# A change to a kernel

A Trainium2 kernel in Tile for eight cores. Each change is traced through the code before it is run; then its result is given, and at the end why.

## The inputs

From the reference program:

~~~python
D_MODEL = 2048
BATCH = 1
SEQ = 256
DEPTH = 1
MIX_WIDTH = D_MODEL
DN_WIDTH = MIX_WIDTH // 2
DN_HEAD_DIM = 128
DN_HEADS = DN_WIDTH // DN_HEAD_DIM
POOL_WIDTH = MIX_WIDTH - DN_WIDTH
POOL_WINDOWS = (2, 4, 8, 16)
POOL_GROUPS = len(POOL_WINDOWS)
POOL_GROUP_DIM = POOL_WIDTH // POOL_GROUPS
SHORT_CONV = 4
CHUNK = 64
D_FF = 5632
FFN_CONV = 3
EPS = 1e-6
IN_WIDTH = 4 * DN_WIDTH + 2 * DN_HEADS + POOL_WIDTH
kernel_name = "hybrid_gdn_pool_convffn"
_drawn_inputs = setup_float32
def setup_float32(seed: int = 0) -> dict:
    key = jax.random.key(0)
    ks = jax.random.split(key, 17)
    nrm = lambda k, shape, s: jax.random.normal(k, shape, dtype=jnp.float32) * s
    L = DEPTH
    dt = jnp.exp(jax.random.uniform(ks[5], (L, DN_HEADS), minval=math.log(1e-3), maxval=math.log(0.1)))
    return {
        "x": nrm(ks[0], (BATCH, SEQ, D_MODEL), 1.0),
        "norm1_w": 1.0 + nrm(ks[1], (L, D_MODEL), 0.02),
        "w_in": nrm(ks[2], (L, D_MODEL, IN_WIDTH), D_MODEL ** -0.5),
        "conv_qkv_w": nrm(ks[3], (L, SHORT_CONV, 3 * DN_WIDTH), SHORT_CONV ** -0.5),
        "a_log": jnp.log(jax.random.uniform(ks[4], (L, DN_HEADS), minval=1.0, maxval=16.0)),
        "dt_bias": dt + jnp.log(-jnp.expm1(-dt)),
        "out_norm_w": 1.0 + nrm(ks[6], (L, DN_HEAD_DIM), 0.02),
        "pool_w": nrm(ks[7], (L, POOL_GROUPS, POOL_GROUP_DIM, POOL_GROUP_DIM), POOL_GROUP_DIM ** -0.5),
        "pool_scale": 1.0 + nrm(ks[8], (L, POOL_WIDTH), 0.02),
        "w_out": nrm(ks[9], (L, MIX_WIDTH, D_MODEL), MIX_WIDTH ** -0.5),
        "norm2_w": 1.0 + nrm(ks[10], (L, D_MODEL), 0.02),
        "w_up": nrm(ks[11], (L, D_MODEL, 2 * D_FF), D_MODEL ** -0.5),
        "conv_ffn_w": nrm(ks[12], (L, FFN_CONV, 2 * D_FF), FFN_CONV ** -0.5),
        "conv_ffn_b": nrm(ks[13], (L, 2 * D_FF), 0.01),
        "w_down": nrm(ks[14], (L, D_FF, D_MODEL), D_FF ** -0.5),
        "final_norm_w": 1.0 + nrm(ks[15], (D_MODEL,), 0.02),
    }
def setup_float32(seed=0):
    import zlib
    import numpy as np
    out = dict(_drawn_inputs(seed))
    spreads = {}
    factors = {'norm1_w': 3.317,
     'out_norm_w': 24.589,
     'pool_scale': 20.493,
     'norm2_w': 13.902,
     'conv_ffn_b': 27.463,
     'final_norm_w': 7.525}
    for name, (base, spread) in spreads.items():
        noise = np.random.default_rng([zlib.crc32(name.encode()), seed]).standard_normal(out[name].shape)
        drawn = base * np.exp(spread * noise) if base else spread * noise
        out[name] = __import__('jax').numpy.asarray(drawn.astype(out[name].dtype))
    for name, factor in factors.items():
        out[name] = (out[name] * factor).astype(out[name].dtype)
    return out
def setup_inputs():
    return {k: jnp.asarray(v).astype(jnp.bfloat16) for k, v in setup_float32(0).items()}
~~~

## The kernel

This version passes the check below. Parts that the changes do not touch are left out, as marked.

~~~python
from contextlib import ExitStack
import ml_dtypes
import numpy as np
import concourse.bass as bass
from concourse import mybir
BF = mybir.dt.bfloat16
F32 = mybir.dt.float32
I32 = mybir.dt.int32
AF = mybir.ActivationFunctionType
OP = mybir.AluOpType
MUL, ADD, SUB = OP.mult, OP.add, OP.subtract
GRP = [list(range(8))]
EPS = 1e-6
# ... lines 14 to 30 left out
def kernel(tc, ins, outs):
# ... lines 32 to 36 left out
    ds = bass.ds
# ... lines 38 to 40 left out
    wk = es.enter_context(tc.sbuf_pool(name="wk", bufs=2))
# ... lines 42 to 47 left out
    def acc(shape, dt=F32):
        return pa.tile(shape, dt, name="acc", tag="acc")
    def gps(shape, dt=F32):
        return pg.tile(shape, dt, name="gps", tag="gps")
    def hold(dma, after):
        tc.add_manual_dep(dma.ins, after.ins.name,
                          mybir.DependencyInfo(mybir.DependencyClass.Sync, mybir.DependencyReason.DATA), reason="DMA turn")
    HS = [slice(0, 128), slice(128, 256)]
    R2 = range(2)
    mm, dve, act, pool = nc.tensor.matmul, nc.vector, nc.scalar, nc.gpsimd
    x, w_in = ins["x"], ins["w_in"]
    wr = w_in[0].rearrange("(k p) c -> p k c", p=128)
    idb = sb.tile([128, 128], BF, name="idb")
# ... lines 61 to 66 left out
    neg_t, neg_s = negs[:, 0, :], negs[:, 1, :]
# ... lines 68 to 90 left out
    for i in R2:
        pool.affine_select(out=upf[:, i, :], in_=upf[:, i, :], compare_op=OP.is_ge, fill=0.0, base=0, pattern=[[1, 128]], channel_multiplier=-1)
    fcw, fcb = ins["conv_ffn_w"][0], ins["conv_ffn_b"]
    tiny = [(prmB[0:2, :], ins["norm2_w"][0, ds(pid * 256, 256)].rearrange("(k p) -> k p", p=128)),
            (prmB[2:4, :], ins["pool_scale"][0, ds(grp * 256, 256)].rearrange("(k p) -> k p", p=128))]
    for gi in R2:
        tiny += [(prmB[4 + 15 * gi:19 + 15 * gi, :], fcw[:, ds(pid * 704 + 5632 * gi, 640)].rearrange("j (r c) -> j r c", c=128)),
                 (prmB[34:37, 64 * gi:64 * gi + 64], fcw[:, ds(pid * 704 + 5632 * gi + 640, 64)]),
                 (prmB[37 + 5 * gi:42 + 5 * gi, :], fcb[0, ds(pid * 704 + 5632 * gi, 640)].rearrange("(r c) -> r c", c=128)),
                 (prmB[47:48, 64 * gi:64 * gi + 64], fcb[0:1, ds(pid * 704 + 5632 * gi + 640, 64)])]
    def load_tiny():
        if tiny:
            o_, i_ = tiny.pop(0)
# ... lines 104 to 106 left out
    w_all = fr.tile([128, 4, 16, 128], BF, name="w_all")
    for kk in range(4):
        nc.sync.dma_start(out=w_all[:, 1, 4 * kk:4 * kk + 4, :], in_=wr[:, 4 * kk:4 * kk + 4, ds(1024 + pid * 128, 128)])
    cb = fr.tile([128, 3 * 128], BF, name="cb")
    nc.sync.dma_start(out=cb[:], in_=cb_d[:, :])
    def load_w(t):
        for kk in range(2):
            nc.sync.dma_start(out=w_all[:, t, 8 * kk:8 * kk + 8, :], in_=wr[:, 8 * kk:8 * kk + 8, ds(1024 * t + pid * 128, 128)])
# ... lines 115 to 117 left out
    w_u = fr.tile([128, 16, 256], BF, name="w_u")
    for kk in range(2):
        nc.sync.dma_start(out=w_u[:, 8 * kk:8 * kk + 8, :], in_=wr[:, 8 * kk:8 * kk + 8, ds(4112 + grp * 256, 256)])
        load_tiny()
    pmat = fr.tile([128, 2, 128], BF, name="pmat")
    nc.sync.dma_start(out=pmat[:], in_=pw_d[ds(pid, 1)].rearrange("g p a t -> (g p) a t"))
    w_p = fr.tile([128, 2, 256], BF, name="w_p")
    nc.sync.dma_start(out=w_p[:], in_=ins["pool_w"][0, ds(grp, 1)].rearrange("g (a p) d -> p (g a) d", p=128))
    load_w(3)
    while tiny:
        load_tiny()
    onw = fr.tile([128, 128], BF, name="onw")
    nc.sync.dma_start(out=onw[:], in_=ins["out_norm_w"][0:1, :].to_broadcast([128, 128]))
    xs = fr.tile([128, 2, 256], BF, name="xs")
    nc.sync.dma_start(out=xs[:], in_=x[0, :, ds(pid * 256, 256)].rearrange("(h p) c -> p h c", p=128))
    w_o = fr.tile([128, 16, 256], BF, name="w_o")
    for kk in (1, 0):
        nc.sync.dma_start(out=w_o[:, 8 * kk:8 * kk + 8, :],
                          in_=ins["w_out"][0, 1024 * kk:1024 * kk + 1024, ds(pid * 256, 256)].rearrange("(k p) c -> p k c", p=128))
    wu = sb.tile([128, 16, 1408], BF, name="wu")
    wur = ins["w_up"][0].rearrange("(k p) c -> p k c", p=128)
    wu_dma = []
    for lo, n in ((0, 256), (256, 256), (512, 192)):
        for gi in R2:
            for kk in range(4):
                wu_dma.append(nc.sync.dma_start(out=wu[:, 4 * kk:4 * kk + 4, 704 * gi + lo:704 * gi + lo + n],
                                                in_=wur[:, 4 * kk:4 * kk + 4, ds(5632 * gi + pid * 704 + lo, n)]))
    wd = sb.tile([128, 8, 5, 256], BF, name="wd")
    wdr = ins["w_down"][0]
    wd_dma = []
    for s in range(5):
        for a in R2:
            wd_dma.append(nc.sync.dma_start(
                out=wd[:, 4 * a:4 * a + 4, s, :],
                in_=wdr.rearrange("(r f) c -> f r c", r=8)[128 * s:128 * s + 128, 4 * a:4 * a + 4, ds(pid * 256, 256)]))
    wd5 = sb.tile([128, 4, 256], BF, name="wd5")
    for r in range(8):
        nc.sync.dma_start(out=wd5[16 * r:16 * r + 16, :, :],
                          in_=wdr[704 * r + 640:704 * r + 704, ds(pid * 256, 256)].rearrange("(j p) c -> p j c", p=16))
    fnw = sb.tile([128, 256], BF, name="fnw")
    nc.sync.dma_start(out=fnw[:], in_=ins["final_norm_w"][ds(pid * 256, 256)].unsqueeze(0).to_broadcast([128, 256]))
# ... lines 159 to 163 left out
    onesb = sb.tile([128, 128], BF, name="onesb")
    onesf = sb.tile([128, 128], F32, name="onesf")
    dummy = sb.tile([128, 1], F32, name="dummy")
    idf = sb.tile([128, 128], F32, name="idf")
    lvl = [cb[:, 128 * i:128 * i + 128] for i in range(3)]
    pc = fr.tile([128, 28], F32, name="pc")
    n1c = pc[:, 0:16]
    diag = fr.tile([128, 8, 128], BF, name="diag")
    eh2 = [sb.tile([128, 16, 128], BF, name=f"eh2{h}") for h in R2]
    ess = [sb.tile([8, 128], F32, name=f"ess{h}") for h in R2]
    ead = [fr.tile([128, 8, 128], BF, name=f"ead{h}") for h in R2]
    eap = fr.tile([128, 8, 256], BF, name="eap")
    ss1 = fr.tile([128, 2], F32, name="ss1")
    rstd1 = fr.tile([128, 2], F32, name="rstd1")
    xT = fr.tile([128, 16, 256], BF, name="xT")
    r1bc = fr.tile([128, 256], F32, name="r1bc")
    cols = sb.tile([128, 12, 2], F32, name="cols")
    _b, g, t0, _t, gc, ngc, ktl, egc, t1, rb, bl, e0 = (cols[:, i, :] for i in range(12))
    adf = fr.tile([128, 2], F32, name="adf")
    raw = fr.tile([128, 3, 260], BF, name="raw")
    s2 = fr.tile([128, 3, 256], BF, name="s2")
    sq_, sk_, sv_ = (s2[:, t, :] for t in range(3))
    ssq = fr.tile([128, 2, 2], F32, name="ssq")
    D = [fr.tile([128, 128], F32, name=f"D{h}") for h in R2]
    DT = [fr.tile([128, 128], F32, name=f"DT{h}") for h in R2]
    cvq = fr.tile([128, 256], F32, name="cvq")
    egrow = fr.tile([128, 128], F32, name="egrow")
    gb = [fr.tile([128, 128], F32, name=f"gb{h}") for h in R2]
    pcb = sb.tile([128, 48], F32, name="pcb")
# ... lines 193 to 197 left out
    dve.memset(epsc, EPS)
    dve.memset(phalf2[:], 0.5)
    dve.memset(epsrow[:], 4 * EPS)
    dve.memset(onesb[:], 1.0)
# ... lines 202 to 204 left out
    pp = gps([128, 16], BF)
    nc.tensor.transpose(pp[:], nrm1[:], idb[0:16, 0:16])
    dve.tensor_copy(n1c, pp[:])
    dve.tensor_copy(idf[:], idb[:])
    def transpose_x(h, kk):
        pt = (gps if kk % 2 else acc)([128, 4, 128], BF)
        for k in range(4):
            nc.tensor.transpose(pt[:, k, :], x_sb[:, h, (kk * 4 + k) * 128:(kk * 4 + k + 1) * 128], idb[:])
        dve.tensor_tensor(out=xT[:, kk * 4:kk * 4 + 4, HS[h]], in0=pt[:],
                          in1=n1c[:, kk * 4:kk * 4 + 4].unsqueeze(2).to_broadcast([128, 4, 128]), op=MUL)
    def square_x(h):
        act.activation(eh2[h][:].rearrange("p k t -> p (k t)"), x_sb[:, h, :], AF.Square, accum_out=ss1[:, h:h + 1])
    def warm(n):
        p = gps([128, 128])
        for i in range(n):
            mm(p[:], idb[:], idb[:], start=(i == 0), stop=(i == n - 1))
# ... lines 221 to 227 stand in the diff
        for k in range(16):
            mm(pb[:].rearrange("p t h -> p (t h)"), xT[:, k, HS[h]], w_ba[:, k, :], start=(k == 0), stop=(k == 15))
        pbs.append(pb)
    square_x(0)
    square_x(1)
    for h in R2:
        for kk in range(4):
            transpose_x(h, kk)
            if (h, kk) == (1, 2):
                dve.tensor_scalar(ss1[:], ss1[:], 1.0 / 2048, EPS, op0=MUL, op1=ADD)
        if h == 0:
            warm(2)
    pool.tensor_tensor(out=rstd1[:], in0=ss1[:], in1=mhalf2, op=OP.pow)
    pt_ = gps([128, 12], BF)
    nc.tensor.transpose(pt_[:], taps[:], idb[0:12, 0:12])
    logits(0)
    logits(1)
    pk = [acc([128, 128]) for _ in R2]
    def proj_k(h, lo, hi):
# ... lines 247 to 259 stand in the diff
        dg = wk.tile([128, 128], F32, name="dg")
        dve.tensor_scalar(dg[:], idf[:], rstd1[:, h:h + 1], None, op0=MUL)
        dgs.append(dg)
    for h in R2:
        dve.tensor_scalar(bl[:, h:h + 1], pbs[h][:, 0, ds(vpid, 1)], rstd1[:, h:h + 1], None, op0=MUL)
    nbeta = cols[:, 3, :]
    proj_k(0, 0, 8)
    rps = gps([128, 256])
    for h in R2:
        mm(rps[:, HS[h]], onesf[:], dgs[h][:], start=True, stop=True)
    act.activation(g, e0, AF.Ln, bias=onec)
    dve.tensor_copy(r1bc[:], rps[:])
    proj_k(0, 8, 16)
    proj_k(1, 0, 6)
    act.activation(t0, bl, AF.Tanh, scale=0.5)
    dve.scalar_tensor_tensor(g, t1, 0.0, g, op0=OP.max, op1=ADD)
    dve.tensor_scalar(g, g, adf[:, 0:1], -1.0, op0=MUL, op1=MUL)
    dve.tensor_tensor(out=raw[:, 1, 3:131], in0=pk[0][:], in1=r1bc[:, HS[0]], op=MUL)
    dve.tensor_scalar(gb[0][:], onesf[:], g[:, 0:1], None, op0=MUL)
    dve.tensor_scalar(nbeta, t0, 1.0, -0.5, op0=ADD, op1=MUL)
    pgc_ = []
    def cumsum():
# ... lines 282 to 292 stand in the diff
        mm(p[:], upf[:, 0, :], gb[h][:], start=False, stop=False)
        mm(p[:], idb[:], neg_s, start=False, stop=True)
        act.activation(D[h][:], p[:], AF.Exp)
# ... lines 296 to 305 stand in the diff
    def conv_q():
        c = cvq
        pool.tensor_scalar(c[:], raw[:, 0, 0:256], pc[:, 16:17], 0.0, op0=MUL, op1=ADD)
        for j in range(1, 4):
            tp = wk.tile([128, 256], F32, name="tapq")
            pool.tensor_scalar(tp[:], raw[:, 0, j:j + 256], pc[:, 16 + j:17 + j], 0.0, op0=MUL, op1=ADD)
            pool.tensor_tensor(out=c[:], in0=c[:], in1=tp[:], op=ADD)
    def conv_v():
        cur["cv"] = acc([128, 256])
        for j in range(4):
            mm(cur["cv"][:], diag[:, 4 + j, :], raw[:, 2, j:j + 256], start=(j == 0), stop=(j == 3))
    def silu2(t, sl, p):
        n = sl.stop - sl.start
# ... lines 319 to 332 stand in the diff
    rk = fr.tile([128, 2], F32, name="rk")
    def inverse(h):
        pq = gps([128, 128])
        conv_k(h, pq[:])
# ... lines 337 to 343 stand in the diff
        dve.tensor_tensor(out=sq[:], in0=sk_[:, HS[h]], in1=sk_[:, HS[h]], op=MUL)
        pss = gps([128, 1])
        mm(pss[:], epsrow[:], onesf[0:1, 0:1], start=True, stop=False)
        mm(pss[:], sq[:], onesb[:, 0:1], start=False, stop=True)
        dve.tensor_scalar(D[h][:], D[h][:], nbeta[:, h:h + 1], None, op0=MUL)
# ... lines 349 to 355 stand in the diff
        dve.tensor_tensor(out=P[:], in0=M[:], in1=lvl[0], op=MUL)
        dve.tensor_tensor(out=PT[:], in0=p[:], in1=lvl[0], op=MUL)
        dve.tensor_tensor(out=T[:], in0=P[:], in1=idb[:], op=ADD)
        Mo = [None] * 3
# ... lines 360 to 366 stand in the diff
        P2, P2T, Q2T = w_("P2", h), w_("P2T", h), w_("Q2T", h)
# ... lines 368 to 388 stand in the diff
            mm(pA[:], Tt[:], Mo[i][:], start=True, stop=True)
            N, NT, NI = w_("N", h), w_("NT", h), w_("NI", h)
# ... lines 391 to 404 stand in the diff
            if i < 2:
                pA = gps([128, 128])
                mm(pA[:], N2[:], Y[:], start=True, stop=True)
                T = w_("T", h)
# ... lines 409 to 415 stand in the diff
    QT = [fr.tile([128, 128], BF, name=f"QT{h}") for h in R2]
    ktm = fr.tile([128, 128], BF, name="ktm")
    qg = fr.tile([128, 128], BF, name="qg")
    gate = fr.tile([128, 2, 128], BF, name="gate")
    uT = fr.tile([128, 2, 144], BF, name="uT")
    yA = fr.tile([128, 256], BF, name="yA")
    yB = fr.tile([16, 256], BF, name="yB")
    opT = fr.tile([128, 2, 128], BF, name="opT")
    woff, vwoff = (tpid % 2) * 112, (vpid % 2) * 112
    cur = {}
    def pj(t, lo, hi):
        if lo == 0:
            cur[t] = acc([128, 256])
        for k in range(lo, hi):
            mm(cur[t][:], w_all[:, t, k, :], xT[:, k, :], start=(k == 0), stop=(k == 15))
# ... lines 431 to 483 stand in the diff
        pool.tensor_tensor(out=rb, in0=rk[:], in1=phalf2[:], op=OP.pow)
    def mk_rb2():
# ... lines 486 to 500 stand in the diff
    po, osc = [None, None], [None, None]
    odT = [fr.tile([128, 128], BF, name=f"odT{h}") for h in R2]
    def mk_wv(h):
        p = gps([128, 128])
        mm(p[:], TT[h][:], (rhsB if h else vb[0])[:], start=True, stop=True)
        dve.tensor_copy(wv[h][:], p[:])
    def mk_po(h):
        po[h] = gps([128, 128])
        if h == 1:
            mm(po[h][:], qg[:], S1[:], start=True, stop=False)
        mm(po[h][:], QT[h][:], wv[h][:], start=(h == 0), stop=True)
        oj = wk.tile([128, 128], BF, name="oj")
        osc[h] = wk.tile([128, 4], F32, name="osc")
        act.activation(oj[:], po[h][:], AF.Square, accum_out=osc[h][:, 0:1])
    def mk_s1():
        p = gps([128, 128])
        mm(p[:], ktm[:], wv[0][:], start=True, stop=True)
        dve.tensor_copy(S1[:], p[:])
    def mk_rhs():
        p = gps([128, 128])
        mm(p[:], sk_[:, HS[1]], S1[:], start=True, stop=True)
        dve.scalar_tensor_tensor(rhsB[:], p[:], nege[:, 1:2], vb[1][:], op0=MUL, op1=ADD)
    def nrm_o(h):
        dve.tensor_scalar(osc[h][:, 1:2], osc[h][:, 0:1], 1.0 / 128, epsq[:, h:h + 1], op0=MUL, op1=ADD)
        pool.tensor_tensor(out=osc[h][:, 2:3], in0=osc[h][:, 1:2], in1=mhalf, op=OP.pow)
    def mk_od(h):
        od = wk.tile([128, 128], BF, name="od")
        dve.scalar_tensor_tensor(od[:], po[h][:], osc[h][:, 2:3], gate[:, h, :], op0=MUL, op1=MUL)
        p = gps([128, 128], BF)
        nc.tensor.transpose(p[:], od[:], idb[:])
        return act.copy(odT[h][:], p[:])
    pend = []
    def send(cc, i, every, mine, pat):
        pend.append((i, every, cc.remote_dma_broadcast_einops(every, mine, remote_sem=cc.sems[i], repeat=pat)))
    def recv(cc, i):
        es_ = [e for e in pend if e[0] == i]
        if es_:
# ... lines 538 to 543 stand in the diff
    e2 = [eh2[h][:].rearrange("p (r m) t -> p r m t", m=2) for h in R2]
    with tc.collective(replica_groups=GRP, shared_outs=[eap[:], ead[0][:], ead[1][:], ess[0][:], e2[0], ess[1][:], e2[1]], sems=7) as cc:
        iA, iB = inverse(0), inverse(1)
        next(iA)
# ... lines 548 to 593 stand in the diff
        nrm_o(1)
        wps = {}
        def w_out_pre(h):
            wps[h] = [acc([128, 128]) for _ in R2]
            for m in R2:
                mm(wps[h][m][:], xs[:, h, HS[m]], idb[:], start=True, stop=False)
            if h == 0:
                recv(cc, 0)
            for m in R2:
                for r in range(8):
                    mm(wps[h][m][:], w_o[:, 8 + r, HS[m]], eap[:, 2 * (r // 2) + h, HS[r % 2]], start=False, stop=False)
        def w_out_half(h):
            h2s = wk.tile([128, 2, 128], BF, name="h2s")
            x2q = wk.tile([128, 2, 128], BF, name="x2q")
            ps_ = wps[h]
            recv(cc, 1 + h)
            for m in R2:
                for r in range(8):
                    mm(ps_[m][:], w_o[:, r, HS[m]], ead[h][:, r, :], start=False, stop=(r == 7))
                act.activation(x2q[:, m, :], ps_[m][:], AF.Square)
                last = dve.tensor_scalar(h2s[:, m, :], ps_[m][:], pcb[:, m:m + 1], None, op0=MUL)
            ps = gps([1, 128])
            for m in R2:
                mm(ps[:], onesb[:, 0:1], x2q[:, m, :], start=(m == 0), stop=(m == 1))
            ssr = wk.tile([1, 128], F32, name="ssr")
            dve.tensor_copy(ssr[:], ps[:])
# ... lines 620 to 627 stand in the diff
            mm(pb[:], ess[h][:], onesf[0:8, 0:1], start=True, stop=True)
            sc = nsc[h] = wk.tile([128, 2], F32, name="sc")
            dve.tensor_scalar(sc[:, 0:1], pb[:], 1.0 / 2048, EPS, op0=MUL, op1=ADD)
            pool.tensor_tensor(out=sc[:, 1:2], in0=sc[:, 0:1], in1=mhalf, op=OP.pow)
            nsc[h] = wk.tile([128, 128], F32, name="dg")
            dve.tensor_scalar(nsc[h][:], idf[:], sc[:, 1:2], None, op0=MUL)
        def norm2_b(h):
            pr = gps([128, 128])
            mm(pr[:], onesf[:], nsc[h][:], start=True, stop=True)
            act.copy(rbc[h][:], pr[:])
# ... lines 638 to 677 stand in the diff
        if i < 10:
            g_, r_ = divmod(i, 5)
            tap = [4 + 15 * g_ + 5 * j + r_ for j in range(3)]
            b_ = 37 + 5 * g_ + r_
        else:
            tap, b_ = [34, 35, 36], 47
        c0 = fw.tile([128, 128], F32, name="c0")
        c1 = fw.tile([128, 128], F32, name="c1")
        c2 = fw.tile([128, 128], BF, name="c2", tag=f"c2_{i}", bufs=1)
        act.activation(c0[:], ub[:, i, o:o + 128], AF.Identity, scale=pcb[:, tap[2]:tap[2] + 1], bias=pcb[:, b_:b_ + 1])
        dve.scalar_tensor_tensor(c1[:], ub[:, i, o - 1:o + 127], pcb[:, tap[1]:tap[1] + 1], c0[:], op0=MUL, op1=ADD)
        dve.scalar_tensor_tensor(c2[:], ub[:, i, o - 2:o + 126], pcb[:, tap[0]:tap[0] + 1], c1[:], op0=MUL, op1=ADD)
        return c2
    def up_tile(h, i):
        return up_ev(h, i, up_mm(h, i))
    glus = {}
    def glu(s, h, cg, cv):
        sg = fw.tile([128, 128], BF, name="sg")
        if s < 5:
            act.activation(sg[:], cg[:], AF.Silu)
            glus[s, h] = dve.tensor_tensor(out=actp[s][:, HS[h]], in0=sg[:], in1=cv[:], op=MUL)
        else:
            act.activation(sg[64:128, :], cg[0:64, :], AF.Silu)
            dve.tensor_tensor(out=actp[s][64:128, HS[h]], in0=sg[64:128, :], in1=cg[64:128, :], op=MUL)
    order = tc.manual_schedule(engines={ET.PE, ET.Pool})
    order.__enter__()
    outs_act = [e[:] for e in eact] + [eact5[:]]
    with tc.collective(replica_groups=GRP, shared_outs=outs_act, sems=6) as cc:
# ... lines 706 to 719 stand in the diff
                    norm2_b(1)
                    cg = [up_ev(1, 0, p0), up_tile(1, 1)]
                else:
                    cg = [up_tile(h, s) for s in ss if s < 5]
                for j, s in enumerate(ss):
                    if s == 5:
                        cg.append(up_tile(h, 10))
                        sqrt_in = cg[1]
                    cv = up_tile(h, 5 + s) if s < 5 else None
                    glu(s, h, cg[j], cv)
                    if s == 1 and h == 0:
                        norm2_a(1)
                        residual()
                    if h == 1:
                        if s < 5:
                            send(cc, s, eact[s][:], actp[s][:], FW)
                        else:
                            for jj in range(4):
                                send(cc, s, eact5[:, jj, :], actp[s][64 + 16 * jj:80 + 16 * jj, :], "R p f -> S (R p) f")
            if ss[0] == 2:
                recv(cc, 0)
                recv(cc, 1)
        for s in range(2, 6):
            recv(cc, s)
    act.activation(dummy[:], sqrt_in[:, 0:1], AF.Sqrt, scale=0.0, bias=onec)
    CP = [[(0, 256)], [(0, 128), (128, 256)]]
    osb = [bk.tile([128, 8, 256], BF, name=f"osb{h}") for h in R2]
    ssf = [wk.tile([128, 2], F32, name=f"ssf{h}") for h in R2]
    sst = [wk.tile([128, 3], F32, name=f"sst{h}") for h in R2]
    def down(h, ci, lo_s, hi_s):
# ... lines 750 to 766 stand in the diff
            dve.tensor_copy(fin[:, n:n + 1].bitcast(F32), ssf[h][:, 0:1])
        send(cc, slot, efin[h][:, :, lo // 2:hi // 2 + last], fin[:], FW)
    def store(h):
        st = sst[h]
        dve.reduce_sum(st[:, 0:1], efin[h][:, :, 128:129].bitcast(F32).rearrange("p r o -> p (r o)"), axis=mybir.AxisListType.X)
        act.activation(st[:, 1:2], st[:, 0:1], AF.Sqrt, scale=1.0 / 2048, bias=epsc)
# ... lines 773 to 780 stand in the diff
        down(1, 0, 0, 4)
        down(0, 0, 4, 6)
        finish(0, 0, cc, 0)
        down(1, 0, 4, 6)
        finish(1, 0, cc, 1)
        down(1, 1, 0, 6)
        recv(cc, 0)
        store(0)
        finish(1, 1, cc, 2)
        recv(cc, 1)
        recv(cc, 2)
# ... lines 792 to 794 left out
~~~

## The check

Each version is built for the chip and then run in the instruction-level simulator with its race detector on. The run must end, and the outputs must be finite and agree with the reference within bounds. A version can fail by a data race, a semaphore race, a deadlock, NaN or inf, wrong values, a read of memory that it has not written, or a refusal by the build. The simulator fills memory that was never written with NaN and refuses most reads of bytes that still belong to an earlier tile. Tile gives a tile its slot at its first write; tiles of one tag take their slots in the order in which the code first writes them, while other ready work may be reordered; a deadlock over slots is found when the kernel is built.

## Change 1, to the kernel above

~~~diff
--- before.py
+++ after.py
@@ -221,7 +221,10 @@
     def mk_diag(i, t):
         for j in range(4):
             c = 16 + 4 * t + j
-            pool.tensor_scalar(diag[:, i + j, :], idb[:], pc[:, c:c + 1], 0.0, op0=MUL, op1=ADD)
+            if t == 1:
+                act.activation(diag[:, i + j, :], idb[:], AF.Copy, scale=pc[:, c:c + 1])
+            else:
+                pool.tensor_scalar(diag[:, i + j, :], idb[:], pc[:, c:c + 1], 0.0, op0=MUL, op1=ADD)
     pbs = []
     def logits(h):
         pb = gps([128, 2, 8])
@@ -247,13 +250,13 @@
         for k in range(lo, hi):
             mm(pk[h][:], w_all[:, 1, k, :], xT[:, k, HS[h]], start=(k == 0), stop=(k == 15))
     dve.tensor_copy(pc[:, 16:28], pt_[:])
+    mk_diag(0, 1)
     dve.tensor_copy(adf[:], adt[:])
     for h in R2:
         dve.tensor_scalar(t1[:, h:h + 1], pbs[h][:, 1, ds(vpid, 1)], rstd1[:, h:h + 1], adf[:, 1:2], op0=MUL, op1=ADD)
     dve.scalar_tensor_tensor(t0, t1, -1.0, t1, op0=MUL, op1=OP.min)
     pool.tensor_tensor(out=e0, in0=ebase2, in1=t0, op=OP.pow)
     pool.tensor_tensor(out=adf[:, 0:1], in0=cst[:, 3:4], in1=adf[:, 0:1], op=OP.pow)
-    mk_diag(0, 1)
     mk_diag(4, 2)
     dgs = []
     for h in R2:
@@ -282,11 +285,13 @@
         pgc = gps([128, 2, 2])
         mm(pgc[:, 0, :], upf[:, 0, :], g, start=True, stop=True)
         mm(pgc[:, 1, :], onesf[:], g, start=True, stop=True)
-        dve.tensor_copy(gc, pgc[:, 0, :])
-        dve.tensor_scalar(ngc, pgc[:, 0, :], -1.0, None, op0=MUL)
-        dve.tensor_tensor(out=ktl, in0=pgc[:, 1, :], in1=gc, op=SUB)
-        act.activation(ktl, ktl, AF.Exp)
-        act.activation(egc, gc, AF.Exp)
+        def post():
+            dve.tensor_copy(gc, pgc[:, 0, :])
+            dve.tensor_scalar(ngc, pgc[:, 0, :], -1.0, None, op0=MUL)
+            dve.tensor_tensor(out=ktl, in0=pgc[:, 1, :], in1=gc, op=SUB)
+            act.activation(egc, gc, AF.Exp)
+            act.activation(ktl, ktl, AF.Exp)
+        return post
     def decay(h):
         p = gps([128, 128])
         mm(p[:], gb[h][:], upf[:, 1, :], start=True, stop=False)
@@ -296,10 +301,12 @@
     def decay_t(h):
         p = gps([128, 128])
         mm(p[:], gb[h][:], upf[:, 0, :], start=True, stop=True)
-        if h == 1:
-            act.activation(egrow[:], p[:], AF.Exp)
-        dve.tensor_tensor(out=DT[h][:], in0=p[:], in1=neg_t, op=ADD)
-        act.activation(DT[h][:], DT[h][:], AF.Exp, bias=ngc[:, h:h + 1])
+        def post():
+            if h == 1:
+                act.activation(egrow[:], p[:], AF.Exp)
+            dve.tensor_tensor(out=DT[h][:], in0=p[:], in1=neg_t, op=ADD)
+            return lambda: act.activation(DT[h][:], DT[h][:], AF.Exp, bias=ngc[:, h:h + 1])
+        return post
     def conv_k(h, p):
         for j in range(4):
             mm(p, diag[:, j, :], raw[:, 1, 128 * h + j:128 * h + j + 128], start=(j == 0), stop=(j == 3))
@@ -319,14 +326,15 @@
         th = wk.tile([128, 256], F32, name="th")
         act.activation(th[:, 0:n], p, AF.Tanh, scale=0.5)
         dve.scalar_tensor_tensor(s2[:, t, sl], th[:, 0:n], 1.0, p, op0=ADD, op1=MUL)
-    def sumsq(t, hs):
+    def sumsq_q():
         sq = wk.tile([128, 256], BF, name="sq")
-        lo, hi = 128 * hs[0], 128 * hs[-1] + 128
-        dve.tensor_tensor(out=sq[:, lo:hi], in0=s2[:, t, lo:hi], in1=s2[:, t, lo:hi], op=MUL)
-        pss = gps([128, 2])
-        for h in hs:
-            mm(pss[:, h:h + 1], sq[:, HS[h]], onesb[:, 0:1], start=True, stop=True)
-        dve.tensor_scalar(ssq[:, t, hs[0]:hs[-1] + 1], pss[:, hs[0]:hs[-1] + 1], 4 * EPS, None, op0=ADD)
+        dve.tensor_tensor(out=sq[:], in0=s2[:, 0, :], in1=s2[:, 0, :], op=MUL)
+        def post():
+            pss = gps([128, 2])
+            for h in R2:
+                mm(pss[:, h:h + 1], sq[:, HS[h]], onesb[:, 0:1], start=True, stop=True)
+            return lambda: dve.tensor_scalar(epsq[:], pss[:], 4 * EPS, 128 * EPS, op0=ADD, op1=MUL)
+        return post
     def w_(nm, h, dt=BF):
         return wk.tile([128, 128], dt, name=nm, tag=f"{nm}{h}")
     TT = [None, None]
@@ -337,7 +345,7 @@
         silu2(1, HS[h], pq[:])
         if h == 0:
             decay(0)
-        yield
+        yield 1
         p = gps([128, 128])
         mm(p[:], sk_[:, HS[h]], sk_[:, HS[h]], start=True, stop=True)
         sq = wk.tile([128, 128], BF, name="sqk")
@@ -349,7 +357,7 @@
         dve.reciprocal(rk[:, h:h + 1], pss[:])
         M = w_("M", h)
         dve.scalar_tensor_tensor(M[:], p[:], rk[:, h:h + 1], D[h][:], op0=MUL, op1=MUL)
-        yield
+        yield 1
         p = gps([128, 128], BF)
         nc.tensor.transpose(p[:], M[:], idb[:])
         P, PT, T = w_("P", h), w_("PT", h), w_("T", h)
@@ -360,7 +368,7 @@
         for i in (1, 2):
             Mo[i] = fr.tile([128, 128], BF, name=f"Mo{h}{i}")
             pool.tensor_tensor(out=Mo[i][:], in0=M[:], in1=lvl[i], op=MUL)
-        yield
+        yield 1
         pA, pB = gps([128, 128]), gps([128, 128])
         mm(pB[:], P[:], PT[:], start=True, stop=True)
         mm(pA[:], PT[:], P[:], start=True, stop=True)
@@ -368,21 +376,21 @@
         act.copy(P2T[:], pB[:])
         dve.tensor_tensor(out=Q2T[:], in0=pB[:], in1=idb[:], op=ADD)
         act.copy(P2[:], pA[:])
-        yield
+        yield 1
         pA, pB = gps([128, 128]), gps([128, 128])
         mm(pA[:], Q2T[:], T[:], start=True, stop=True)
         mm(pB[:], P2[:], P2T[:], start=True, stop=True)
         T2, Q4T = w_("T2", h), w_("Q4T", h)
         act.copy(T2[:], pA[:])
         dve.tensor_tensor(out=Q4T[:], in0=pB[:], in1=idb[:], op=ADD)
-        yield
+        yield 1
         pA, pB = gps([128, 128]), gps([128, 128])
         mm(pA[:], Q4T[:], T2[:], start=True, stop=True)
         mm(pB[:], T2[:], Q4T[:], start=True, stop=True)
         T, Tt = w_("T", h), w_("Tt", h)
         act.copy(T[:], pA[:])
         dve.tensor_copy(Tt[:], pB[:])
-        yield
+        yield 1
         for i in (1, 2):
             pA, pB = gps([128, 128]), gps([128, 128])
             mm(pB[:], Mo[i][:], Tt[:], start=True, stop=True)
@@ -391,14 +399,14 @@
             dve.tensor_tensor(out=NI[:], in0=pB[:], in1=idb[:], op=ADD)
             act.copy(NT[:], pB[:])
             act.copy(N[:], pA[:])
-            yield
+            yield 1
             pA, pB = gps([128, 128]), gps([128, 128])
             mm(pA[:], NI[:], T[:], start=True, stop=True)
             mm(pB[:], N[:], NT[:], start=True, stop=True)
             Y, N2 = w_("Y", h), w_("N2", h)
             act.copy(Y[:], pA[:])
             dve.tensor_tensor(out=N2[:], in0=pB[:], in1=idb[:], op=ADD)
-            yield
+            yield 1
             pB = gps([128, 128])
             mm(pB[:], Y[:], N2[:], start=True, stop=True)
             Tt = w_("Tt", h)
@@ -409,7 +417,7 @@
                 act.copy(T[:], pA[:])
             dve.tensor_copy(Tt[:], pB[:])
             TT[h] = Tt
-            yield
+            yield 1
     epsq = fr.tile([128, 2], F32, name="epsq")
     nege = fr.tile([128, 2], F32, name="nege")
     vb = [fr.tile([128, 128], BF, name=f"vb{h}") for h in R2]
@@ -431,53 +439,63 @@
     def pj_raw(t):
         dve.tensor_tensor(out=raw[:, t, 3:259], in0=cur[t][:], in1=r1bc[:], op=MUL)
     def pj_silu(t):
-        silu2(t, slice(0, 256), (cur["cv"] if t else cvq)[:])
+        src = (cur["cv"] if t else cvq)[:]
+        th = wk.tile([128, 256], F32, name="th")
+        act.activation(th[:], src, AF.Tanh, scale=0.5)
+        return lambda: dve.scalar_tensor_tensor(s2[:, t, :], th[:], 1.0, src, op0=ADD, op1=MUL)
     def pj_u(c, lo, hi):
         if lo == 0:
-            cur["u"] = acc([128, 144])
+            cur["u", c] = acc([128, 144])
         for k in range(lo, hi):
-            mm(cur["u"][:], w_u[:, k, 128 * c:128 * c + 128], xT[:, k, ds(woff, 144)], start=(k == 0), stop=(k == 15))
+            mm(cur["u", c][:], w_u[:, k, 128 * c:128 * c + 128], xT[:, k, ds(woff, 144)], start=(k == 0), stop=(k == 15))
     def ev_u(c):
-        dve.tensor_tensor(out=uT[:, c, :], in0=cur["u"][:], in1=r1bc[:, ds(vwoff, 144)], op=MUL)
+        dve.tensor_tensor(out=uT[:, c, :], in0=cur["u", c][:], in1=r1bc[:, ds(vwoff, 144)], op=MUL)
     def pool_mix():
         pA, pB = acc([128, 256]), gps([16, 256])
         for c in R2:
             mm(pA[:], uT[:, c, 0:128], w_p[:, c, :], start=(c == 0), stop=(c == 1))
         for c in R2:
             mm(pB[:], uT[:, c, 128:144], w_p[:, c, :], start=(c == 0), stop=(c == 1))
-        dve.tensor_copy(yA[:], pA[:])
-        act.copy(yB[:], pB[:])
+        def post():
+            dve.tensor_copy(yA[:], pA[:])
+            act.copy(yB[:], pB[:])
+        return post
     def pool_out():
         p = acc([128, 2, 128])
         for c in R2:
             mm(p[:, c, :], yA[:, 128 * c:128 * c + 128], pmat[:, 0, :], start=True, stop=False)
             mm(p[:, c, :], yB[:, 128 * c:128 * c + 128], pmat[0:16, 1, :], start=False, stop=True)
-        for c in R2:
-            dve.tensor_scalar(opT[:, c, :], p[:, c, :], pcb[:, 2 + c:3 + c], None, op0=MUL)
+        def post():
+            for c in R2:
+                dve.tensor_scalar(opT[:, c, :], p[:, c, :], pcb[:, 2 + c:3 + c], None, op0=MUL)
+            send(cc, 0, eap[:], opT[:].rearrange("p c t -> p (c t)"), FW)
+        return post
     def pj_z(h, lo, hi):
         if lo == 0:
-            cur["z"] = acc([128, 128])
+            cur["z", h] = acc([128, 128])
         for k in range(lo, hi):
-            mm(cur["z"][:], xT[:, k, HS[h]], w_all[:, 3, k, :], start=(k == 0), stop=(k == 15))
+            mm(cur["z", h][:], xT[:, k, HS[h]], w_all[:, 3, k, :], start=(k == 0), stop=(k == 15))
     def ev_z(h):
         zt = wk.tile([128, 128], F32, name="zt")
         th = wk.tile([128, 128], F32, name="thz")
-        dve.tensor_scalar(zt[:], cur["z"][:], rstd1[:, h:h + 1], 0.5, op0=MUL, op1=MUL)
+        dve.tensor_scalar(zt[:], cur["z", h][:], rstd1[:, h:h + 1], 0.5, op0=MUL, op1=MUL)
         act.activation(th[:], zt[:], AF.Tanh)
-        dve.scalar_tensor_tensor(zt[:], th[:], 1.0, zt[:], op0=ADD, op1=MUL)
-        dve.tensor_tensor(out=gate[:, h, :], in0=zt[:], in1=onw[:], op=MUL)
+        def post():
+            dve.scalar_tensor_tensor(zt[:], th[:], 1.0, zt[:], op0=ADD, op1=MUL)
+            dve.tensor_tensor(out=gate[:, h, :], in0=zt[:], in1=onw[:], op=MUL)
+        return post
     def mk_vb(h):
         p = gps([128, 128], BF)
         nc.tensor.transpose(p[:], sv_[:, HS[h]], idb[:])
-        dve.tensor_scalar(vb[h][:], p[:], rb[:, h:h + 1], None, op0=MUL)
+        return lambda: dve.tensor_scalar(vb[h][:], p[:], rb[:, h:h + 1], None, op0=MUL)
     def mk_qt(h):
         p = gps([128, 128])
         mm(p[:], sk_[:, HS[h]], sq_[:, HS[h]], start=True, stop=True)
-        dve.tensor_tensor(out=QT[h][:], in0=p[:], in1=DT[h][:], op=MUL)
+        return lambda: dve.tensor_tensor(out=QT[h][:], in0=p[:], in1=DT[h][:], op=MUL)
     def mk_ktm():
         p = gps([128, 128], BF)
         nc.tensor.transpose(p[:], sk_[:, HS[0]], idb[:])
-        dve.tensor_scalar(ktm[:], p[:], ktl[:, 0:1], None, op0=MUL)
+        return lambda: dve.tensor_scalar(ktm[:], p[:], ktl[:, 0:1], None, op0=MUL)
     def mk_qg():
         dve.tensor_tensor(out=qg[:], in0=sq_[:, HS[1]], in1=egrow[:], op=MUL)
     def mk_rb():
@@ -486,15 +504,13 @@
         dve.scalar_tensor_tensor(rb, rb, -0.5, nbeta, op0=MUL, op1=MUL)
         dve.tensor_tensor(out=nege[:], in0=rk[:], in1=nbeta, op=MUL)
         dve.tensor_tensor(out=nege[:], in0=nege[:], in1=egc, op=MUL)
-    def mk_epsq():
-        dve.tensor_scalar(epsq[:], ssq[:, 0, :], 128 * EPS, None, op0=MUL)
     def raw_k1():
         dve.tensor_tensor(out=raw[:, 1, 131:259], in0=pk[1][:], in1=r1bc[:, HS[1]], op=MUL)
         dve.tensor_scalar(gb[1][:], onesf[:], g[:, 1:2], None, op0=MUL)
     def mk_pcb():
         p = gps([128, 128], BF)
         nc.tensor.transpose(p[:], prmB[:], idb[:])
-        act.copy(pcb[:], p[:, 0:48])
+        return lambda: act.copy(pcb[:], p[:, 0:48])
     S1 = fr.tile([128, 128], BF, name="S1")
     rhsB = fr.tile([128, 128], BF, name="rhsB")
     wv = [fr.tile([128, 128], BF, name=f"wv{h}") for h in R2]
@@ -538,6 +554,17 @@
             cc.wait_inc(cc.sems[i], sum(e[2] for e in es_), acquire=[e[1] for e in es_])
         for e in es_:
             pend.remove(e)
+    def up_mm(h, i):
+        p = gps([128, 128])
+        for k in range(16):
+            if i < 10:
+                base = i * 128 if i < 5 else 704 + (i - 5) * 128
+                w = wu[:, k, base:base + 128]
+            else:
+                w = wmix[0][:, k, :]
+            mm(p[:], w, eh2[h][:, k, :], start=(k == 0), stop=(k == 15))
+        return p
+    wmix = []
     x2f = sb.tile([128, 2, 256], F32, name="x2f")
     rbc = [sb.tile([128, 128], F32, name=f"rbc{h}") for h in R2]
     FW = "R p f -> S p R f"
@@ -548,46 +575,64 @@
         proj_k(1, 6, 14)
         next(iA)
         proj_k(1, 14, 16)
+        pj(0, 0, 3)
+        next(iA)
         raw_k1()
-        pj(0, 0, 5)
-        next(iB)
-        decay(1)
-        pj(0, 5, 8)
+        pj(0, 3, 6)
         units = lambda f, t, lo, hi, c=1, w=1: [(c, (lambda k=k: f(t, k, k + w))) for k in range(lo, hi, w)]
-        fill = units(pj, 0, 8, 16) + [(1, cumsum), (0, lambda: pj_raw(0)), (0, mk_rb), (2, lambda: decay_t(0))]
-        fill += units(pj, 2, 0, 4) + [(0, conv_q), (2, lambda: decay_t(1))] + units(pj, 2, 4, 16)
-        fill += [(0, lambda: pj_raw(2))] + units(pj_u, 0, 0, 6, 1.13, 2) + [(4, conv_v)] + units(pj_u, 0, 6, 12, 1.13, 2)
-        fill += [(0, lambda: pj_silu(0)), (0, lambda: pj_silu(2))] + units(pj_u, 0, 12, 16, 1.13, 2)
-        fill += [(0, lambda: ev_u(0)), (1, lambda: sumsq(0, [0, 1])), (0, mk_rb2)] + units(pj_u, 1, 0, 8, 1.13, 2)
-        fill += [(1, lambda: mk_vb(0)), (1, lambda: mk_qt(0)), (0, mk_epsq)] + units(pj_u, 1, 8, 16, 1.13, 2)
-        fill += [(0, lambda: ev_u(1)), (1, mk_pcb), (1, mk_ktm)] + units(pj_z, 0, 0, 4, 1, 2)
-        fill += [(4, pool_mix), (1, lambda: mk_vb(1)), (0, mk_qg)] + units(pj_z, 0, 4, 12, 1, 2)
-        fill += [(2, pool_out), (0, lambda: send(cc, 0, eap[:], opT[:].rearrange("p c t -> p (c t)"), FW))] + units(pj_z, 0, 12, 16, 1, 2)
-        fill += [(0, lambda: ev_z(0)), (1, lambda: mk_qt(1))] + units(pj_z, 1, 0, 16, 1, 2) + [(0, lambda: ev_z(1))]
+        fill = units(pj, 0, 6, 8) + [(3, lambda: decay(1))] + units(pj, 0, 8, 16) + [(1, cumsum), (0, lambda: pj_raw(0)), (0, mk_rb)]
+        fill += units(pj, 2, 0, 4) + [(0, conv_q), (2, lambda: decay_t(0))] + units(pj, 2, 4, 10) + [(2, lambda: decay_t(1))] + units(pj, 2, 10, 16)
+        fill += units(pj_u, 0, 0, 2, 1.13, 2) + [(0, lambda: pj_raw(2))] + units(pj_u, 0, 2, 8, 1.13, 2) + [(4, conv_v)] + units(pj_u, 0, 8, 12, 1.13, 2)
+        fill += [(0, lambda: pj_silu(0)), (0, lambda: pj_silu(2))] + units(pj_u, 0, 12, 16, 1.13, 2) + units(pj_u, 1, 0, 2, 1.13, 2)
+        fill += [(0, lambda: ev_u(0)), (1, sumsq_q), (0, mk_rb2, "rb2")] + units(pj_u, 1, 2, 8, 1.13, 2)
+        fill += [(1, lambda: mk_vb(0), "vb0"), (1, lambda: mk_qt(0), "qt0")] + units(pj_u, 1, 8, 16, 1.13, 2)
+        fill += units(pj_z, 0, 0, 4, 1, 2) + [(0, lambda: ev_u(1)), (1, mk_pcb), (1, mk_ktm, "ktm")] + units(pj_z, 0, 4, 8, 1, 2)
+        fill += [(4, pool_mix), (1, lambda: mk_vb(1), "vb1"), (0, mk_qg, "qg")] + units(pj_z, 0, 8, 16, 1, 2)
+        fill += [(2, pool_out), (0, lambda: ev_z(0)), (1, lambda: mk_qt(1), "qt1")]
+        fill += units(pj_z, 1, 0, 16, 1, 2) + [(0, lambda: ev_z(1))]
+        posts, done = [], set()
+        def step(name, f):
+            r = f()
+            if callable(r):
+                posts.append((name, r))
+            else:
+                done.add(name)
+        def need(*names):
+            while not done.issuperset(names):
+                spend(1)
         def spend(n):
-            while fill and n > 0:
-                c, f = fill.pop(0)
-                f()
+            now = posts[:]
+            posts.clear()
+            for f in now:
+                step(*f)
+            while fill and (n > 0 or fill[0][0] == 0):
+                c, f, *name = fill.pop(0)
+                step(name[0] if name else None, f)
                 n -= c
-            while fill and fill[0][0] == 0:
-                fill.pop(0)[1]()
-        while True:
-            a = next(iA, 0)
+        def scan_a():
+            need("vb0")
+            mk_wv(0)
+            yield 1
+            need("qt0", "ktm")
+            mk_po(0)
+            mk_s1()
+            nrm_o(0)
+            yield 1
+        b, rest = 1, scan_a()
+        while b != 0:
+            if next(iA, 0) == 0:
+                next(rest, 0)
             spend(2.5)
             b = next(iB, 0)
             spend(2.5)
-            if a == 0 and b == 0:
-                break
-        mk_wv(0)
-        spend(2)
-        mk_po(0)
-        mk_s1()
-        nrm_o(0)
-        spend(3)
+        for _ in rest:
+            spend(2)
+        need("vb1", "rb2")
         mk_rhs()
         spend(2)
         mk_wv(1)
-        spend(99)
+        while fill or posts:
+            spend(99)
         tA = mk_od(0)
         send(cc, 1, ead[0][:], odT[0][:], FW)
         mk_po(1)
@@ -620,8 +665,9 @@
             for m in R2:
                 dve.tensor_copy(x2f[:, m, HS[h]], ps_[m][:])
             send(cc, 4 + 2 * h, e2[h], h2s[:], "R p m t -> S p R m t")
-            send(cc, 3 + 2 * h, ess[h][:], ssr[:], "R p f -> S (R p) f")
-            return last
+            if h == 0:
+                send(cc, 3, ess[0][:], ssr[:], "R p f -> S (R p) f")
+            return last, ssr
         nsc = {}
         def norm2_a(h):
             pb = gps([128, 1])
@@ -638,40 +684,39 @@
         w_out_pre(0)
         tB = mk_od(1)
         send(cc, 2, ead[1][:], odT[1][:], FW)
-        oA = w_out_half(0)
+        oA, _ = w_out_half(0)
         act.activation(dummy[:], onec, AF.Silu)
         w_out_pre(1)
-        oB = w_out_half(1)
-        for lo, hi, after in ((6, 8, tA), (8, 10, tB), (10, 14, oA), (14, 99, oB)):
+        oB, ssrB = w_out_half(1)
+        for lo, hi, after in ((6, 8, tA), (8, 10, oA), (10, 99, oB)):
             for d in wu_dma[lo:hi]:
                 hold(d, after)
-        for i in (3, 4, 5, 6):
-            recv(cc, i)
+        recv(cc, 3)
+        recv(cc, 4)
+        p0 = up_mm(0, 0)
+        norm2_a(0)
+        send(cc, 5, ess[1][:], ssrB[:], "R p f -> S (R p) f")
+        p1 = up_mm(0, 1)
+        norm2_b(0)
+        recv(cc, 5)
+        recv(cc, 6)
     order.__exit__(None, None, None)
     front.__exit__(None, None, None)
     bk = es.enter_context(tc.sbuf_pool(name="back", bufs=1, reuse_waits="tile"))
     ub = bk.tile([128, 11, 258], BF, name="ub")
     dve.memset(ub[:, :, 0:2], 0.0)
-    wmix = bk.tile([128, 16, 128], BF, name="wmix")
+    wmix.append(bk.tile([128, 16, 128], BF, name="wmix"))
     eact = [bk.tile([128, 8, 256], BF, name=f"eact{s}") for s in range(5)]
     eact5 = bk.tile([128, 4, 256], BF, name="eact5")
     actp = [bk.tile([128, 256], BF, name=f"actp{s}") for s in range(6)]
     efin = [bk.tile([128, 8, 129], I32, name=f"efin{h}") for h in R2]
-    yacc = [acc([128, 256]) for _ in R2]
+    yacc = [[acc([128, 256])], [acc([128, 128]), gps([128, 128])]]
     def residual():
         for h in R2:
-            for m in range(2):
-                mm(yacc[h][:, HS[m]], x2f[:, m, HS[h]], idf[:], start=(m == 0), stop=False, skip_group_check=True)
-    def up_mm(h, i):
-        p = gps([128, 128])
-        for k in range(16):
-            if i < 10:
-                base = i * 128 if i < 5 else 704 + (i - 5) * 128
-                w = wu[:, k, base:base + 128]
-            else:
-                w = wmix[:, k, :]
-            mm(p[:], w, eh2[h][:, k, :], start=(k == 0), stop=(k == 15))
-        return p
+            for m in R2:
+                y = yacc[h][m * h]
+                o = 0 if h else 128 * m
+                mm(y[:, o:o + 128], x2f[:, m, HS[h]], idf[:], start=(m == 0 or h == 1), stop=False, skip_group_check=True)
     def up_ev(h, i, p):
         o = 2 + h * 128
         dve.tensor_tensor(out=ub[:, i, o:o + 128], in0=p[:], in1=rbc[h][:], op=MUL)
@@ -706,14 +751,10 @@
         for ss in ((0, 1), (2, 3), (4, 5)):
             if ss[0] == 4:
                 for g_ in R2:
-                    w_c = dve.tensor_copy(wmix[:, :, 64 * g_:64 * g_ + 64], wu[:, :, 704 * g_ + 640:704 * g_ + 704])
+                    w_c = dve.tensor_copy(wmix[0][:, :, 64 * g_:64 * g_ + 64], wu[:, :, 704 * g_ + 640:704 * g_ + 704])
                     hold(w_c, glus[2, 1])
             for h in R2:
                 if ss[0] == 0 and h == 0:
-                    p0 = up_mm(0, 0)
-                    norm2_a(0)
-                    p1 = up_mm(0, 1)
-                    norm2_b(0)
                     cg = [up_ev(0, 0, p0), up_ev(0, 1, p1)]
                 elif ss[0] == 0:
                     p0 = up_mm(1, 0)
@@ -750,17 +791,17 @@
         lo, hi = CP[h][ci]
         for s in range(lo_s, min(hi_s, 5)):
             for r in range(8):
-                mm(yacc[h][:, lo:hi], eact[s][:, r, HS[h]], wd[:, r, s, lo:hi], start=False, stop=False, skip_group_check=True)
+                mm(yacc[h][ci][:], eact[s][:, r, HS[h]], wd[:, r, s, lo:hi], start=False, stop=False, skip_group_check=True)
         if hi_s == 6:
             for a in range(4):
-                mm(yacc[h][:, lo:hi], eact5[:, a, HS[h]], wd5[:, a, lo:hi], start=False, stop=(a == 3), skip_group_check=True)
+                mm(yacc[h][ci][:], eact5[:, a, HS[h]], wd5[:, a, lo:hi], start=False, stop=(a == 3), skip_group_check=True)
     def finish(h, ci, cc, slot):
         lo, hi = CP[h][ci]
-        n, last, p = (hi - lo) // 2, ci == len(CP[h]) - 1, yacc[h]
+        n, last, p = (hi - lo) // 2, ci == len(CP[h]) - 1, yacc[h][ci]
         fin = wk.tile([128, n + last], I32, name="fin", tag=f"fin{h}{ci}", bufs=1)
         fj = wk.tile([128, 256], BF, name="fj")
-        act.activation(fj[:, lo:hi], p[:, lo:hi], AF.Square, accum_out=ssf[h][:, ci:ci + 1])
-        dve.tensor_tensor(out=fin[:, 0:n].bitcast(BF), in0=p[:, lo:hi], in1=fnw[:, lo:hi], op=MUL)
+        act.activation(fj[:, lo:hi], p[:], AF.Square, accum_out=ssf[h][:, ci:ci + 1])
+        dve.tensor_tensor(out=fin[:, 0:n].bitcast(BF), in0=p[:], in1=fnw[:, lo:hi], op=MUL)
         if last and ci:
             dve.tensor_tensor(out=fin[:, n:n + 1].bitcast(F32), in0=ssf[h][:, 0:1], in1=ssf[h][:, 1:2], op=ADD)
         elif last:
@@ -773,8 +814,11 @@
         dve.reciprocal(st[:, 2:3], st[:, 1:2])
         for c in range(4):
             rs = slice(2 * c, 2 * c + 2)
-            dve.tensor_scalar(osb[h][:, rs, :], efin[h][:, rs, 0:128].bitcast(BF), st[:, 2:3], None, op0=MUL)
-            (nc.sync if c % 2 == 0 else nc.scalar).dma_start(out=out[0, HS[h], 512 * c:512 * c + 512],
+            if h == 1 and c == 1:
+                act.activation(osb[h][:, rs, :], efin[h][:, rs, 0:128].bitcast(BF), AF.Copy, scale=st[:, 2:3])
+            else:
+                dve.tensor_scalar(osb[h][:, rs, :], efin[h][:, rs, 0:128].bitcast(BF), st[:, 2:3], None, op0=MUL)
+            (nc.scalar if h == 1 and c % 2 else nc.sync).dma_start(out=out[0, HS[h], 512 * c:512 * c + 512],
                                                              in_=osb[h][:, rs, :].rearrange("p r c -> p (r c)"))
     with tc.collective(replica_groups=GRP, shared_outs=[efin[0][:], efin[1][:]], sems=3) as cc:
         down(0, 0, 0, 4)
~~~

### Trace

1. Hunks in order.
- `mk_diag`: for t == 1 the four `diag` blocks come from `act.activation(..., AF.Copy, scale=pc[:, c:c+1])`, and the call moves up to just after the `pc[:, 16:28]` copy.
- `cumsum`, `decay_t`, `sumsq_q`, `pj_silu`, `pool_mix`, `pool_out`, `mk_vb`, `mk_qt`, `mk_ktm`, `mk_pcb`: evacuation is split off as a returned `post`, so gps/acc tiles live longer; in `ev_z` only the part on SBUF tiles is split off. `epsq` is written directly and `ssq` falls out of use.
- `yield` becomes `yield 1`. `cur["u", c]` and `cur["z", h]` are keyed per block.
- `up_mm` moves earlier, with `wmix` a list.
- A new `fill` list with names, plus `step`, `need`, `spend`, `scan_a`.
- `w_out_half(1)` no longer sends `ess[1]`. Holds change. `p0`, `norm2_a(0)`, `p1`, `norm2_b(0)` enter the first collective.
- `yacc[1]` becomes one acc and one gps tile. `down`, `finish` and `residual` are re-indexed.
- `store`: one scaling on ScalarE, DMA queues changed.

2. `mk_diag`. Are the operands written and legal? `dve.tensor_copy(pc[:, 16:28], pt_[:])` is the line before, and c runs 20..23. The Trainium skill (ScalarE: Activation LUTs) gives scale as an immediate or a [128,1] pointer and lists copy in every table set. `pc` is F32 in SBUF, `idb` and `diag` are BF in SBUF. `mk_diag(4, 2)` stays on Pool. Both complete in code before `conv_k` and `conv_v`. Closed.

3. Does the deferral ever place a reader before its writer in code? Dependencies follow code order, so the loop is run by hand. Each generator has 12 yields: 6, then 3 for each of i=1,2. Before the loop iA takes steps 1, 2, 3 and `pj(0)` has done k 0..5. `raw_k1` has written `raw[:,1,131:259]` and `gb[1]`.
- Trip 1: iA 4. Spend: pj0 k=6, 7, `decay(1)` (2.5-1-1-3 = -2.5). iB 1 reads `raw[:,1,...]`, written. Spend: k 8..10.
- Trip 2: iA 5; k 11..13; iB 2 multiplies `D[1]` (written in trip 1) and writes `rk[:,1]`. Spend: k 14, 15, `cumsum` (-0.5), then the zero items `pj_raw(0)` and `mk_rb`. Both `rk` columns exist.
- Trip 3: iA 6. The cumsum post writes `gc, ngc, ktl, egc`; pj2 k 0..2. iB 3; pj2 k=3, `conv_q`, `decay_t(0)`.
- Trip 4: the `decay_t(0)` post adds, and its second-stage Exp runs in the following spend, after `ngc`. pj2 k 4..9.
- Trip 5: `decay_t(1)`, k=10; then its post writes `egrow`; k 11..13.
- Trip 6: Exp for `DT[1]`; k 14, 15, u0 k=0, `pj_raw(2)`; then u0 k 2, 4, 6.

4. Trips 7 to 10 of the same count.
- Trip 7: `conv_v` alone (-1.5), after `pj_raw(2)`. Then u0 k=8, 10 leave 0.24, both `pj_silu`, u0 k=12.
- Trip 8: the silu posts write `s2[:,0]` and `s2[:,2]` first. Then u0 k=14, u1 k=0, `ev_u(0)`, `sumsq_q` (-0.76), `mk_rb2`. `sumsq_q` reads `s2[:,0]`, already written. Next spend: its matmul post; u1 k 2, 4, 6.
- Trip 9: iA 12 sets `TT[0]`. The `epsq` post runs; vb0, qt0, u1 k=8. Next: both posts; u1 k 10..14.
- Trip 10: iA returns 0, `scan_a` finds vb0 done, `mk_wv(0)`. Spend: z0 k 0, 2, `ev_u(1)`, `mk_pcb`. Next: pcb post, ktm, z0 k 4, 6.

5. Trips 11 to 13. Could `pool_out` read `yA` in the same spend that issued `pool_mix`?
- Trip 11: `need("qt0", "ktm")` calls `spend(1)`, which runs the ktm post and `pool_mix` (cost 4, ending that spend). `mk_po(0)`, `mk_s1`, `nrm_o(0)` follow; `wv[0]`, `QT[0]`, `ktm` and `epsq` are written. Next spend: the `pool_mix` post writes `yA`, `yB`; vb1, `mk_qg`, z0 k 8, 10. After iB 11: vb1 post, z0 k 12, 14, `pool_out`, `ev_z(0)`. So `yA` comes one spend earlier.
- Trip 12: the `pool_out` post uses `pcb` (trip 10) and sends slot 0; `gate` 0; qt1, z1 k 0, 2; then qt1 post, z1 k 4..8.
- Trip 13: z1 k 10..14, `ev_z(1)`; iB returns 0; the last spend writes `gate` 1.
`fill` and `posts` are empty, so `spend(99)` runs nothing and `need` cannot spin. `mk_rhs`, `mk_wv(1)`, `mk_po(1)` find `S1`, `vb[1]`, `nege`, `TT[1]`, `qg`, `QT[1]` written.

6. Can longer-lived PSUM tiles close a slot cycle? The pool depths are in lines left out, so cycles are sought in the data. A cycle in the data needs a reader that depends on later PE work.
- Most posts read their own tile and values written earlier; in the data none needs a later matmul.
- An exception is `po[0]`: its reader `mk_od(0)` needs `gate` 0, hence z0 matmuls after `mk_po(0)`. It pins one gps slot through iB 11 and 12, whose `pA, pB` need two more. Z tiles use acc.
- `pbs` already held two gps tiles until `bl` was formed, while `transpose`-type and `rps` tiles pass through. Three slots suffice here, and nothing printed suggests fewer.
- acc: u1 starts before `ev_u(0)` in code in the worst reading, but u0 is complete by then. The same holds for z0 before `ev_u(1)`. `pool_out` needs `pA` evacuated anyway.
- `th`: two live tiles on a `wk` tag with `bufs=2`, enough.

7. First collective's tail. `recv(3)` and `recv(4)` acquire `ess[0]` and `e2[0]`, sent by `w_out_half(0)`, before `up_mm(0, 0)` and `norm2_a(0)` read them. Could delaying send 5 make cores wait on each other? Its Pool position follows the pow of `norm2_a(0)`, which needs send 3 of all cores; each core issues sends 4, 3 and 6 before that pow. No cycle. `recv(5)` follows send 5 in code, so `pend` has its entry. `ssrB` is one of two `ssr` tiles, and nothing rewrites it. `p0` and `p1` wait for `rbc[0]`, which needs `pr`: three gps slots, as in the old order. `up_mm` with i < 10 does not touch the empty `wmix`; the append precedes `up_tile(h, 10)`.

8. Holds: `up_mm(0, 0)` and `(0, 1)` read `wu` columns 0..255, which are DMAs 0..3, not held. DMAs 8, 9 wait on `oA`, 10 onward on `oB`; `xs`, `w_o` and the small loads stand before them in code. No return edge.

9. `yacc`. `yacc[h][m * h]` gives index 0 twice for h=0 (offsets 0 and 128, start only on m=0) and 0, 1 for h=1 (offset 0, start on both). The Trainium skill (PSUM) says a start clears a whole bank's bits, so h=0's second half overwrites then accumulates correctly, and h=1 has separate tiles. `down(1, ci)` writes 128 columns of its own tile; `finish` reads `p[:]` with 256 or 128 columns against matching `fnw` and `fj` slices. The gps tile pins one slot during the FFN; in h=1 that makes `yacc`, `p0`, `pr`: three again.

10. `epsq = (ss + 4*EPS) * 128*EPS` equals the old two steps. `store` uses a Copy with an F32 [128,1] scale, SBUF to SBUF; the DMAs write distinct column ranges.

11. Weighing: every moved read has its writer earlier in code, and semaphore slots match sends to recvs. The riskiest new access is `pool_out` reading `yA` and `yB`, closed by `pool_mix` costing 4 and its post leading the following spend. The remaining doubt is the unseen gps depth. The forecast is a pass.

Verdict before the run: it passes the check (chance of passing: 85 in 100).

### Result

The version passed the check.

## Why change 1 passed

A near version read memory that it had not written, or went out of bounds:

~~~text
concourse.bass_interp.WorkerFailure: Worker process crashed during simulation: 1 (exit code 1), 2 (exit code 1), 3 (exit code 1), 4 (exit code 1), 5 (exit code 1), 6 (exit code 1), 7 (exit code 1), 8 (exit code 1)
Worker 1 raised RuntimeError: Attempt to read data for sbuf tensor ktm_447 (id: 69) accessed memory that's uninitialized
(The other workers' errors are in this exception's `raised`, and on stderr.)
~~~

From that version to this one (the hunks that bear on the fault; one other is left out):

~~~diff
--- before.py
+++ after.py
@@ -585,27 +585,34 @@
         fill += units(pj_u, 0, 0, 2, 1.13, 2) + [(0, lambda: pj_raw(2))] + units(pj_u, 0, 2, 8, 1.13, 2) + [(4, conv_v)] + units(pj_u, 0, 8, 12, 1.13, 2)
         fill += [(0, lambda: pj_silu(0)), (0, lambda: pj_silu(2))] + units(pj_u, 0, 12, 16, 1.13, 2) + units(pj_u, 1, 0, 2, 1.13, 2)
-        fill += [(0, lambda: ev_u(0)), (1, sumsq_q), (0, mk_rb2)] + units(pj_u, 1, 2, 8, 1.13, 2)
-        fill += [(1, lambda: mk_vb(0)), (1, lambda: mk_qt(0))] + units(pj_u, 1, 8, 16, 1.13, 2)
-        fill += units(pj_z, 0, 0, 4, 1, 2) + [(0, lambda: ev_u(1)), (1, mk_pcb), (1, mk_ktm)] + units(pj_z, 0, 4, 8, 1, 2)
-        fill += [(4, pool_mix), (1, lambda: mk_vb(1)), (0, mk_qg)] + units(pj_z, 0, 8, 16, 1, 2)
-        fill += [(2, pool_out), (0, lambda: ev_z(0)), (1, lambda: mk_qt(1))]
+        fill += [(0, lambda: ev_u(0)), (1, sumsq_q), (0, mk_rb2, "rb2")] + units(pj_u, 1, 2, 8, 1.13, 2)
+        fill += [(1, lambda: mk_vb(0), "vb0"), (1, lambda: mk_qt(0), "qt0")] + units(pj_u, 1, 8, 16, 1.13, 2)
+        fill += units(pj_z, 0, 0, 4, 1, 2) + [(0, lambda: ev_u(1)), (1, mk_pcb), (1, mk_ktm, "ktm")] + units(pj_z, 0, 4, 8, 1, 2)
+        fill += [(4, pool_mix), (1, lambda: mk_vb(1), "vb1"), (0, mk_qg, "qg")] + units(pj_z, 0, 8, 16, 1, 2)
+        fill += [(2, pool_out), (0, lambda: ev_z(0)), (1, lambda: mk_qt(1), "qt1")]
         fill += units(pj_z, 1, 0, 16, 1, 2) + [(0, lambda: ev_z(1))]
-        posts = []
+        posts, done = [], set()
+        def step(name, f):
+            r = f()
+            if callable(r):
+                posts.append((name, r))
+            else:
+                done.add(name)
+        def need(*names):
+            while not done.issuperset(names):
+                spend(1)
         def spend(n):
             now = posts[:]
             posts.clear()
             for f in now:
-                r = f()
-                if callable(r):
-                    posts.append(r)
+                step(*f)
             while fill and (n > 0 or fill[0][0] == 0):
-                c, f = fill.pop(0)
-                r = f()
-                if callable(r):
-                    posts.append(r)
+                c, f, *name = fill.pop(0)
+                step(name[0] if name else None, f)
                 n -= c
         def scan_a():
+            need("vb0")
             mk_wv(0)
             yield 1
+            need("qt0", "ktm")
             mk_po(0)
             mk_s1()
~~~

The place that could most easily break is `mk_s1`, whose matmul reads `ktm`. Splitting `mk_ktm` defers its only write, `dve.tensor_scalar(ktm[:], p[:], ktl[:, 0:1], ...)`, to the next `spend`. By the costs, `mk_ktm` is issued in the spend after the tenth `next(iB, 0)`. The following trip finds `iA` exhausted and resumes `scan_a` before any further spend, so that write is still waiting in `posts`.

Here `need("qt0", "ktm")` stands before `mk_po(0)` and `mk_s1()`. "qt0" is already in `done` and "ktm" is not, so `spend(1)` runs the pending post and `step` adds "ktm". The write then precedes the read in code.

The near version has the same units and costs but no `need`. Its `mk_s1` reads `ktm` one spend before the write, which fits "sbuf tensor ktm_447 ... uninitialized"; the message names no instruction, but `mk_s1` holds the only printed read of `ktm`.

The rule comes from the code: a deferred writer must be emitted before its reader, because a read emitted earlier has no write to depend on.

On a chip. No chip run of this version is shown, and a pass in the simulator leaves that open.

The trace in hindsight. The forecast was right. Step 5 decided it: `need("qt0", "ktm")` "runs the ktm post" before `mk_s1`. The trip counts in steps 3 to 5 agree with the costs.

Step 6 is false in "iB 11 and 12, whose `pA, pB` need two more": for i = 2 the twelfth resume allocates only `pB`, since `pA` stands under `if i < 2`. Its count of three at iB 11 also leaves out the tile of `mk_vb(1)`: that post is emitted only in the spend after iB 11, so in code order four gps tiles are live there. By its data that post needs no later matmul, and the pass shows that the tile closes no cycle. Step 6 also lets `rps` pass while `pbs` is held, but the reads that form `bl` are emitted before `rps` is first written.

Step 11 ranked `pool_out` reading `yA` as riskiest; the near run broke at `ktm`, which step 5 had closed.

Steps 6, 7 and 9 rested on a gps depth that is left out. The pass settles that no slot deadlock is found at build; the exact depth stays unknown.

To carry over. When a change splits evacuations into callbacks run by a later `spend`, simulate the cost counter up to each direct reader and check that the callback, not just its matmul, has been emitted first.
